# A change to a kernel

A Trainium2 kernel in Tile. Each change is traced through the code before it is run; then its result is given, and at the end why.

## The inputs

From the reference program:

~~~python
D_MODEL = 1024
BATCH = 1
SEQ = 1024
DEPTH = 1
N_META = 16
D_CONV = D_MODEL
CONV_WIDTH = 31
HG_HEADS = 8
HG_DK = 128
HG_DV = D_MODEL // HG_HEADS
D_HK = HG_HEADS * HG_DK
D_HV = HG_HEADS * HG_DV
CHUNK = 64
EPS = 1e-6
SPLIT_SIZES = (D_CONV, D_CONV, D_CONV, D_HK, D_HK, D_HV, D_HV, D_MODEL, D_MODEL)
D_IN = D_CONV * 3 + D_HK * 2 + D_HV * 2 + D_MODEL * 2
kernel_name = "hybrid_conformer_hgrn2_gated_block"
_first_inputs = setup_inputs
_narrow_inputs = setup_inputs
_drawn_inputs = setup_inputs
def setup_inputs(seed: int = 0) -> dict:
    key = jax.random.key(seed)
    ks = jax.random.split(key, 16)
    f32 = jnp.float32
    nrm = lambda k, shape, s: jax.random.normal(k, shape, f32) * s
    return {
        "x": nrm(ks[0], (BATCH, SEQ, D_MODEL), 1.0),
        "meta_tokens": nrm(ks[1], (N_META, D_MODEL), 1.0),
        "norm_g": 1.0 + nrm(ks[2], (DEPTH, D_MODEL), 0.02),
        "w_in": nrm(ks[3], (DEPTH, D_MODEL, D_IN), D_MODEL ** -0.5),
        "conv_w": nrm(ks[4], (DEPTH, CONV_WIDTH, D_CONV), CONV_WIDTH ** -0.5),
        "conv_b": nrm(ks[5], (DEPTH, D_CONV), 0.02),
        "ln_g": 1.0 + nrm(ks[6], (DEPTH, D_CONV), 0.02),
        "ln_b": nrm(ks[7], (DEPTH, D_CONV), 0.02),
        "w_conv_out": nrm(ks[8], (DEPTH, D_CONV, D_MODEL), D_CONV ** -0.5),
        "lb_logits": nrm(ks[9], (DEPTH + 1, D_HK), 0.5),
        "gnorm_g": 1.0 + nrm(ks[10], (DEPTH, D_HV), 0.02),
        "w_rec_out": nrm(ks[11], (DEPTH, D_HV, D_MODEL), D_HV ** -0.5),
        "w_out": nrm(ks[12], (DEPTH, D_MODEL, D_MODEL), D_MODEL ** -0.5),
        "final_g": 1.0 + nrm(ks[13], (D_MODEL,), 0.02),
    }
def setup_inputs(seed=0):
    import zlib
    import numpy as np
    out = dict(_first_inputs(seed))
    spreads = {}
    factors = {'norm_g': 5.198,
     'conv_b': 7.996,
     'ln_g': 8.0,
     'ln_b': 8.0,
     'lb_logits': 3.279,
     'gnorm_g': 8.0,
     'final_g': 2.742}
    for name, (base, spread) in spreads.items():
        noise = np.random.default_rng([zlib.crc32(name.encode()), seed]).standard_normal(out[name].shape)
        drawn = base * np.exp(spread * noise) if base else spread * noise
        out[name] = __import__('jax').numpy.asarray(drawn.astype(out[name].dtype))
    for name, factor in factors.items():
        out[name] = (out[name] * factor).astype(out[name].dtype)
    return out
def setup_inputs(seed=0):
    out = dict(_narrow_inputs(seed))
    wider = {'ln_g': 5.31, 'ln_b': 5.58, 'gnorm_g': 4.03, 'final_g': 3.09}
    for name, times in wider.items():
        mean = out[name].mean()
        out[name] = (mean + times * (out[name] - mean)).astype(out[name].dtype)
    return out
def setup_inputs(seed=0):
    import zlib
    import numpy as np
    out = dict(_drawn_inputs(seed))
    spreads = {}
    factors = {}
    for name, (base, spread) in spreads.items():
        noise = np.random.default_rng([zlib.crc32(name.encode()), seed]).standard_normal(out[name].shape)
        drawn = base * np.exp(spread * noise) if base else spread * noise
        out[name] = __import__('jax').numpy.asarray(drawn.astype(out[name].dtype))
    for name, factor in factors.items():
        out[name] = (out[name] * factor).astype(out[name].dtype)
    return out
~~~

## The kernel

This version passes the check below. Parts that the changes do not touch are left out, as marked.

~~~python
from contextlib import ExitStack
import concourse.bass as bass
import concourse.tile as tile
from concourse import mybir
from concourse.masks import make_identity
from concourse._compat import with_exitstack
F32 = mybir.dt.float32
F32R = mybir.dt.float32r
I32 = mybir.dt.int32
U8 = mybir.dt.uint8
AF = mybir.ActivationFunctionType
ALU = mybir.AluOpType
PSUM = bass.MemoryType.PSUM
P = 128
D = 1024
KT = 8
T = 1024
NM = 16
L = T + NM
LH = 528
LX = 2 * LH
NC = 8
EPS = 1e-6
TAPS = 31
MAGIC = 1597463007.0
FB = ((0, 264, 0), (264, 264, 264), (LH + NM, 256, LH), (LH + NM + 256, 256, LH + 256))
RB = ((NM, 512, 0), (LH + NM, 512, 512))
RB0 = ((0, 512, 0), (512, 512, 512))
# ... lines 29 to 37 stand in the diff
@with_exitstack
def hybrid_kernel(ctx: ExitStack, tc: tile.TileContext, xT, xtok, wv, wp, wro, wco, wout, prm, fg, msk, out):
    nc = tc.nc
    act, dve, pe = nc.scalar, nc.vector, nc.tensor
    const = ctx.enter_context(tc.tile_pool(name="const", bufs=1))
    big = ctx.enter_context(tc.tile_pool(name="big", bufs=SLOTS))
# ... lines 44 to 46 left out
    dram = ctx.enter_context(tc.tile_pool(name="dram", bufs=1, space=bass.MemoryType.DRAM))
    first = ExitStack()
    qx = first.enter_context(tc.tile_pool(name="qx", bufs=2))
    wpool = first.enter_context(tc.tile_pool(name="wpool", bufs=3))
    def tok(c):
        return NM + c * P + (NM if c >= 4 else 0)
    def slot(name, n=LX, dt=F32, parts=P):
        return big.tile([parts, n], dt, name=name, tag="s")
    def mm_bank():
        return pmm.tile([P, 512], F32, name="mm", tag="mm")
    def hg_bank():
# ... lines 58 to 74 left out
    dve.tensor_tensor(out=lbe, in0=lbl.rearrange("p (a k) -> p a k", a=2),
                      in1=lbm.unsqueeze(1).broadcast_to([P, 2, KT]), op=ALU.subtract)
    act.activation(out=lbe, in_=lbe, func=AF.Exp)
    lbs = const.tile([P, KT], F32, name="lbs")
    dve.tensor_tensor(out=lbs, in0=lbe[:, 0, :], in1=lbe[:, 1, :], op=ALU.add)
# ... lines 80 to 83 left out
    dve.tensor_scalar(out=oml, in0=lb, scalar1=-1.0, scalar2=1.0, op0=ALU.mult, op1=ALU.add)
    def rsqrt(out_ap, ms, n, tag):
        h = small.tile([P, n], F32, name=f"rh_{tag}", tag=f"rh{n}")
        dve.tensor_scalar(out=h, in0=ms, scalar1=0.5, scalar2=None, op0=ALU.mult)
        y = small.tile([P, n], F32, name=f"ry_{tag}", tag=f"ry{n}")
        dve.tensor_scalar(out=y.bitcast(I32), in0=ms.bitcast(I32), scalar1=-0.5, scalar2=MAGIC,
                          op0=ALU.mult, op1=ALU.add)
        t = small.tile([P, n], F32, name=f"rt_{tag}", tag=f"rt{n}")
        for it in range(3):
            dve.tensor_tensor(out=t, in0=y, in1=y, op=ALU.mult)
            dve.tensor_tensor(out=t, in0=t, in1=h, op=ALU.mult)
# ... lines 95 to 100 stand in the diff
        tc.add_manual_dep(ins.ins, mark.ins.name,
                          mybir.DependencyInfo(mybir.DependencyClass.NoSync, mybir.DependencyReason.DATA),
                          reason="prefetch distance")
    def in_order(ld):
        if first_loads:
            gated(ld, first_loads[0])
        first_loads[:] = [ld]
    def split(src, hi, lo):
        act.copy(out=hi, in_=src)
        dve.tensor_tensor(out=lo, in0=src, in1=hi.bitcast(F32), op=ALU.subtract)
    def split_dma(src, hi, lo):
        act.copy(out=hi, in_=src)
        act.activation(out=lo, in_=hi.bitcast(F32), func=AF.Copy, scale=-1.0)
        nc.gpsimd.dma_start(out=lo, in_=src, accum_op=ALU.add)
    def load_w(src, n=KT * P, chain=False, cuts=None, then=None):
        raw = wpool.tile([P, n], F32, name="wraw", tag="wraw", bufs=2)
        hi = wpool.tile([P, n], F32R, name="whi", tag="whi", bufs=3)
        lo = wpool.tile([P, n], F32R, name="wlo", tag="wlo", bufs=3)
        cuts = cuts or (0, n)
        for o0, o1 in zip(cuts, cuts[1:]):
            ld = nc.sync.dma_start(out=raw[:, o0:o1], in_=src[:, o0:o1])
# ... lines 122 to 125 left out
            (split if chain else split_dma)(raw[:, o0:o1], hi[:, o0:o1], lo[:, o0:o1])
# ... lines 127 to 129 left out
        return hi, lo
# ... lines 131 to 133 left out
    def load_x(k):
        x = slot(f"x{k}")
        hi = slot(f"xhi{k}", dt=F32R)
        lo = slot(f"xlo{k}", dt=F32R)
        xs.append(x)
        xhi.append(hi)
        xlo.append(lo)
        cuts = (0, NM + 2 * P, LX) if k == 0 else (0, LX)
        for p0, p1 in zip(cuts, cuts[1:]):
            in_order(nc.sync.dma_start(out=x[:, p0:p1], in_=xT[:, k, p0:p1]))
        for p0, p1 in zip(cuts, cuts[1:]):
            act.activation(out=hi[:, p0:p1], in_=x[:, p0:p1], func=AF.Copy, scale=norm_g[:, k:k + 1])
            dve.scalar_tensor_tensor(out=lo[:, p0:p1], in0=x[:, p0:p1], scalar=norm_g[:, k:k + 1],
                                     in1=hi[:, p0:p1].bitcast(F32), op0=ALU.mult, op1=ALU.subtract)
    w_v0.append(load_w(wv[0, 0], chain=True, cuts=(0, 256, KT * P), then=lambda: load_x(0)))
    for k in range(KT):
# ... lines 150 to 155 left out
        else:
            sq = slot("sq")
            act.activation(out=sq, in_=xs[k], func=AF.Square)
            dve.tensor_tensor(out=s2, in0=s2, in1=sq, op=ALU.add)
    vmm = []
    def v_mm(ps, k, c, ws, hi, lo, pair, first, last, shared):
        whi, wlo = (w[:, (k % 4) * 256:(k % 4 + 1) * 256] for w in ws[k // 4])
        kw = {"skip_group_check": True} if shared else {}
        if c < NC:
            p0 = tok(c)
            a, b = hi[k][:, p0:p0 + P], lo[k][:, p0:p0 + P]
            pe.matmul(ps, lhsT=a, rhs=whi, start=first, stop=False, **kw)
            pe.matmul(ps, lhsT=a, rhs=wlo, start=False, stop=False, **kw)
            mm = pe.matmul(ps, lhsT=b, rhs=whi, start=False, stop=last, **kw)
        else:
            pe.matmul(ps[0:2 * NM], lhsT=pair[k], rhs=whi, start=first, stop=False, **kw)
            mm = pe.matmul(ps[0:NM], lhsT=hi[k][:, 0:NM], rhs=wlo, start=False, stop=last, **kw)
        vmm[:] = [mm]
    vm = slot("vm", D, parts=2 * NM)
    def meta_pair(hi, lo, name):
        t = const.tile([P, 2, NM], F32R, name=name)
        nc.gpsimd.tensor_copy(out=t[:, 0, :], in_=hi[:, 0:NM].bitcast(F32))
        nc.gpsimd.tensor_copy(out=t[:, 1, :], in_=lo[:, 0:NM].bitcast(F32))
        return t.rearrange("p a n -> p (a n)")
    vt = [None] * NC
    w_v1 = [load_w(wv[1, a], chain=True) for a in range(2)]
    xpair = [meta_pair(xhi[k], xlo[k], f"xpair{k}") for k in range(KT)]
    v0_banks = [mm_bank() for _ in range(4)] + [hg_bank()]
# ... lines 184 to 189 left out
    pb = hg_bank()
    for c in range(NC):
# ... lines 192 to 195 left out
    dve.tensor_scalar(out=ms[:, 0:8], in0=pb[:, 0:8], scalar1=EPS, scalar2=None, op0=ALU.add)
    dve.tensor_scalar(out=ms[0:2 * NM, 8:9], in0=pb[0:2 * NM, 8:9], scalar1=EPS, scalar2=None, op0=ALU.add)
    rtok = const.tile([P, 9], F32, name="rtok")
    rsqrt(rtok, ms, 9, "x")
    def diag_tok(r):
        dg = slot("diag", T)
# ... lines 202 to 206 left out
    def bcast_tok(dg):
        res = []
        for b in range(2):
            ps = hg_bank()
# ... lines 211 to 213 left out
    unit = [0.0]
    def v_evac(q, c, ps, scaled):
        n = P if c < NC else 2 * NM
        for a in range(2):
            src = ps[0:n, a * P:(a + 1) * P]
            h = 2 * q + a
            dst = vt[h][:, c * P:(c + 1) * P] if c < NC else vm[:, h * P:(h + 1) * P]
            if scaled:
                act.activation(out=dst, in_=src, func=AF.Copy, scale=rtok[0:n, c:c + 1])
            else:
                act.copy(out=dst, in_=src)
    for a in range(2):
        vt[a] = slot(f"v{a}", T)
    for c in range(9):
        v_evac(0, c, v0_banks[c // 2][:, (c % 2) * 256:(c % 2 + 1) * 256], True)
    def v_quarter(q, ws, hi, lo, pair, scaled):
        for a in range(2):
            vt[2 * q + a] = slot(f"v{2 * q + a}", T)
        for c in range(9):
            ps = hg_bank() if scaled and c < 2 else mm_bank()
            for k in range(KT):
                v_mm(ps[:, 0:256], k, c, ws, hi, lo, pair, k == 0, k == KT - 1, False)
                unit[0] = 0.33 if c < NC else 0.22
                yield
            v_evac(q, c, ps, scaled)
    v1 = v_quarter(1, w_v1, xhi, xlo, xpair, True)
    for _ in range(16):
# ... lines 241 to 244 left out
    pb2 = hg_bank()
    gated(pe.matmul(pb2[:, 0:NM], lhsT=ones[0:NM, :], rhs=dgm, start=True, stop=True), vmm[0])
    act.copy(out=rbc[:, 0:NM], in_=pb2[:, 0:NM])
    for b, ps in enumerate(bcast_tok(diag_tok(rtok[:, 0:8]))):
        act.copy(out=rbc[:, b * LH + NM:(b + 1) * LH], in_=ps)
        if b == 0:
            act.copy(out=rbc[:, LH:LH + NM], in_=ps[:, 512 - NM:512])
    def wslice(w, k):
        if isinstance(w, tuple):
            return w[k // 4][:, (k % 4) * P:(k % 4 + 1) * P]
        return w[:, k * P:(k + 1) * P]
    def project(w, xh, xl, blocks):
        whi, wlo = w
        for i, (o, n, dst) in enumerate(blocks):
            ps = mm_bank()
            for k in range(KT):
                a, b = wslice(whi, k), wslice(wlo, k)
                mm = pe.matmul(ps[:, 0:n], lhsT=a, rhs=xh[k][:, o:o + n], start=(k == 0), stop=False)
# ... lines 263 to 269 stand in the diff
            yield dst, n, ps
    oT_d = dram.tile([KT, P, T], F32, name="oT_d")
    TT = dve.tensor_tensor
    def halves(t, m):
        return t.rearrange("p (b two m) -> p b two m", two=2, m=m)
    def score(K, Qv, s0, s1, w):
        ps = hg_bank()
        for c in range(NC):
# ... lines 278 to 281 left out
        return ps[:, 0:48 * NC].rearrange("p (c x) -> p c x", x=48)
    def put(dst, off, data):
        n = 1
        for d in dst.shape[1:]:
            n *= d
        m = mk[:, off:off + n]
        if len(dst.shape) == 4:
            m = m.rearrange("p (a b c) -> p a b c", b=dst.shape[2], c=dst.shape[3])
        elif len(dst.shape) == 3:
            m = m.rearrange("p (a b) -> p a b", b=dst.shape[2])
        dve.copy_predicated(out=dst, mask=m, data=data)
# ... lines 293 to 296 left out
        TT(out=SP[:, :, 1], in0=Pv[:, :, 2], in1=Pv[:, :, 3], op=ALU.mult)
        TT(out=SP[:, :, 0], in0=Pv[:, :, 1], in1=SP[:, :, 1], op=ALU.mult)
        TT(out=Pn, in0=Pv[:, :, 0], in1=SP[:, :, 0], op=ALU.mult)
    def hgrn(j, Fg, K, QD):
# ... lines 301 to 303 left out
        at = slot("attn", T).rearrange("p (c t) -> p c t", c=NC)
        nc.gpsimd.memset(at, 0.0)
        ad = small.tile([P, NC, 32], F32, name="attnd")
        nc.gpsimd.memset(ad, 0.0)
        F2 = Fr.rearrange("p (j e) -> p e j", e=2)
        TT(out=QD[:, 2, :], in0=QD[:, 1, :], in1=F2[:, 1, :], op=M)
        yield
# ... lines 311 to 319 left out
        TT(out=K2[:, 0, :], in0=K2[:, 0, :], in1=Fg.rearrange("p (j e) -> p e j", e=2)[:, 1, :], op=M)
        PA = slot("PA", L)
        P2 = PA[:, 0:520]
        TT(out=P2, in0=Fg.rearrange("p (j e) -> p e j", e=2)[:, 0, :],
           in1=Fg.rearrange("p (j e) -> p e j", e=2)[:, 1, :], op=M)
        P2v = PA[:, 8:520].rearrange("p (b i) -> p i b", i=4)
        TT(out=QX4[:, 2:7:4], in0=QX4[:, 4:6], in1=P2v[:, 1:3].unsqueeze(3).broadcast_to([P, 2, 128, 2]), op=M)
        TT(out=QX4[:, 3], in0=QX4[:, 6], in1=P2v[:, 1].unsqueeze(2).broadcast_to([P, 128, 2]), op=M)
# ... lines 328 to 330 left out
        yield
        p2 = score(Kr, QX, 1, 7, 8)
        QY = qx.tile([P, 7, 256], F32, name="QY", tag="qx")
        placed.add(j)
# ... lines 335 to 348 left out
        TT(out=K8, in0=K8, in1=SP.unsqueeze(3).broadcast_to([P, 130, 3, 2]), op=M)
        P8v = P8[:, 2:130].rearrange("p (b i) -> p i b", i=4)
        TT(out=QY4[:, 2:7:4], in0=QY4[:, 4:6], in1=P8v[:, 1:3].unsqueeze(3).broadcast_to([P, 2, 32, 8]), op=M)
        TT(out=QY4[:, 3], in0=QY4[:, 6], in1=P8v[:, 1].unsqueeze(2).broadcast_to([P, 32, 8]), op=M)
        pv = p2.rearrange("p c (s b e) -> p s c b e", s=6, e=2)
        adv = ad.rearrange("p c (b i e) -> p i c b e", i=4, e=2)
        for g0, g1, i0, off in ((0, 3, 1, 384), (3, 5, 2, 576), (5, 6, 3, 704)):
            n = g1 - g0
            dve.copy_predicated(out=adv[:, i0:i0 + n], data=pv[:, g0:g1],
                                mask=mk[:, off:off + 64 * n].rearrange("p (s c b e) -> p s c b e", s=n, c=NC, e=2))
        yield
        p3 = score(Kr, QY, 1, 7, 8)
        Q = slot("Q", T)
        Qt = Q.rearrange("p (b i u) -> p i b u", i=4, u=8)
        TT(out=Qt[:, 1:4], in0=QY4[:, 1:4],
           in1=P8v[:, 0].unsqueeze(1).unsqueeze(3).broadcast_to([P, 3, 32, 8]), op=M)
# ... lines 365 to 367 left out
        suffix(P8[:, 2:130].rearrange("p (b i) -> p b i", i=4), SP2, P32)
        K32 = Kr.rearrange("p (b j u) -> p b j u", j=4, u=8)[:, :, 0:3]
        TT(out=K32, in0=K32, in1=SP2.unsqueeze(3).broadcast_to([P, 32, 3, 8]), op=M)
        dve.tensor_scalar(out=K[:, 0:8], in0=K[:, 0:8], scalar1=P8[:, 1:2], scalar2=None, op0=M)
        for g0, g1, i0, off in ((0, 3, 1, 768), (3, 5, 2, 960), (5, 6, 3, 1088)):
# ... lines 373 to 378 stand in the diff
        for m in (32, 64):
            ps = hg_bank()
            if m == 32:
                for c in range(NC):
                    for hf in range(2):
# ... lines 384 to 386 left out
                for hf in range(2):
                    act.copy(out=at[hf * 64:hf * 64 + 32, :, hf * 64 + 32:hf * 64 + 64],
                             in_=ps[hf * 64:hf * 64 + 32, 0:256].rearrange("p (c t) -> p c t", c=NC))
            else:
                for c in range(NC):
# ... lines 392 to 394 left out
                act.copy(out=at[0:64, :, 64:128], in_=ps[0:64, :].rearrange("p (c t) -> p c t", c=NC))
            n = T // m
# ... lines 397 to 404 left out
            yield
        KTt = slot("KT", T)
        km = small.tile([P, 2, NM], F32, name="km")
        nc.gpsimd.tensor_copy(out=km, in_=K[:, 0:NM].unsqueeze(1).broadcast_to([P, 2, NM]))
        pk = [hg_bank(), hg_bank()]
        for c in range(NC):
            dst = pk[c // 4][:, (c % 4) * P:(c % 4 + 1) * P]
            if c < 7:
                pe.transpose(dst, Kr[:, c * P:(c + 1) * P], ident)
            else:
                pe.transpose(dst[0:2 * NM, :], km.rearrange("p a n -> p (a n)"), ident)
# ... lines 416 to 418 left out
        yield
        S = slot("S", T)
        pd = [hg_bank(), hg_bank()]
        dS = []
        for c in range(NC):
            dst = pd[c // 4][:, (c % 4) * P:(c % 4 + 1) * P]
            dS.append(dst)
            if c == 0:
                pe.matmul(dst, lhsT=KTt[0:2 * NM, 896:1024], rhs=vm[:, j * P:(j + 1) * P], start=True, stop=True)
            else:
                pe.matmul(dst, lhsT=KTt[:, (c - 1) * P:c * P], rhs=vt[j][:, (c - 1) * P:c * P],
                          start=True, stop=True)
        act.copy(out=S[:, 0:P], in_=dS[0])
        for c in range(1, NC):
            dve.scalar_tensor_tensor(out=S[:, c * P:(c + 1) * P], in0=S[:, (c - 1) * P:c * P],
                                     scalar=Pm[:, c - 1:c], in1=dS[c], op0=ALU.mult, op1=ALU.add)
        yield
        o_n = slot("on", T)
        ss = small.tile([P, NC], F32, name="ss")
        po = []
        for b in range(2):
            ps = hg_bank()
            po.append(ps)
            for c in range(4 * b, 4 * b + 4):
                dst = ps[:, (c % 4) * P:(c % 4 + 1) * P]
                pe.matmul(dst, lhsT=at[:, c, :], rhs=vt[j][:, c * P:(c + 1) * P], start=True, stop=False)
                pe.matmul(dst, lhsT=Q[:, c * P:(c + 1) * P], rhs=S[:, c * P:(c + 1) * P], start=False, stop=True)
# ... lines 446 to 449 left out
            yield
        mso = small.tile([P, NC], F32, name="mso")
        dve.tensor_scalar(out=mso, in0=ss, scalar1=1.0 / P, scalar2=EPS, op0=ALU.mult, op1=ALU.add)
        ro = small.tile([P, NC], F32, name="ro")
        rsqrt(ro, mso, NC, "o")
# ... lines 455 to 458 left out
        yield
        oT = slot("oT", T)
        for b in range(2):
            ps = hg_bank()
# ... lines 463 to 467 left out
    hh, hl, hpair = [], [], []
    h_d = dram.tile([KT, P, LX], F32, name="h_d")
    jobs = []
    def normalise():
        hs = []
        for k in range(KT + 1):
            if k < KT:
# ... lines 475 to 478 left out
                nc.gpsimd.dma_start(out=h_d[k], in_=h)
                hh.append(slot(f"hh{k}", dt=F32R))
                hl.append(slot(f"hl{k}", dt=F32R))
                act.copy(out=hh[k], in_=h)
            if k > 0:
# ... lines 484 to 489 stand in the diff
            Fg = slot("F", L)
            K = slot("K", L)
            for blk in project(w, hh, hl, FB):
                yield
                if blk is None:
# ... lines 495 to 498 left out
                dve.tensor_scalar(out=fs, in0=fs, scalar1=oml[:, j:j + 1], scalar2=lb[:, j:j + 1],
                                  op0=ALU.mult, op1=ALU.add)
                dve.tensor_scalar(out=K[:, o:o + n], in0=fs, scalar1=-1.0, scalar2=1.0,
                                  op0=ALU.mult, op1=ALU.add)
            head[j] = (Fg, K)
        return run
    def q_job(j):
        def run(w):
            while j > 0 and j - 1 not in placed:
                step(bg)
            QD = qx.tile([P, 3, 512], F32, name="QD", tag="qx")
            for blk in project(w, hh, hl, RB):
                yield
# ... lines 512 to 519 left out
            bg.append(hgrn(j, *head.pop(j), QD))
        return run
    def v_job(q):
        def run(ws):
            if not hpair:
                hpair.extend(meta_pair(hh[k], hl[k], f"hpair{k}") for k in range(KT))
            yield from v_quarter(q, ws, hh, hl, hpair, False)
        return run
    conv = [None] * KT
    csum = []
    glu = {}
    def conv_start(j, a):
        cj = slot(f"c{j}", T)
        conv[j] = cj
        dve.tensor_scalar(out=cj, in0=a[:, NM:L], scalar1=cw[:, j, TAPS - 1:TAPS], scalar2=conv_b[:, j:j + 1],
                          op0=ALU.mult, op1=ALU.add)
        cbg.append(conv_taps(j, a, cj))
    def gb_job(j):
        def run(w):
            sg = slot("glu", L)
            for blk in project(w, hh, hl, FB):
                yield
                if blk is None:
                    continue
                o, n, ps = blk
                act.activation(out=sg[:, o:o + n], in_=ps[:, 0:n], func=AF.Sigmoid)
            glu[j] = sg
        return run
    def ga_job(j):
        def run(w):
            a = glu.pop(j)
            for blk in project(w, hh, hl, FB):
                yield
                if blk is None:
                    continue
                o, n, ps = blk
                TT(out=a[:, o:o + n], in0=a[:, o:o + n], in1=ps[:, 0:n], op=ALU.mult)
            conv_start(j, a)
        return run
    def conv_taps(j, a, cj):
        for d in range(1, TAPS):
            p0 = max(NM, d)
            dst = cj[:, p0 - NM:T]
            dve.scalar_tensor_tensor(out=dst, in0=a[:, p0 - d:L - d], scalar=cw[:, j, TAPS - 1 - d:TAPS - d],
                                     in1=dst, op0=ALU.mult, op1=ALU.add)
            yield
        if j == 0:
            cs = slot("csum", T)
            nc.gpsimd.tensor_copy(out=cs, in_=cj)
            csum.append(cs)
        else:
            TT(out=csum[0], in0=csum[0], in1=cj, op=ALU.add)
        if j < NSPILL:
            nc.gpsimd.dma_start(out=c_d[j], in_=cj)
# ... lines 574 to 579 stand in the diff
                next(q[0])
                return True
            except StopIteration:
                q.pop(0)
        return False
    def drain(q):
        while step(q):
            pass
    def tick():
        count[0] += unit[0]
# ... lines 590 to 596 stand in the diff
        count[2] += unit[0]
        if count[2] >= SUM_GAP:
            count[2] = 0.0
            step(sbg)
    SECT = {"glu": (1, 0), "rec": (5, 7), "z": (2, 6)}
    sums = {kind: dram.tile([4, KT, P, 512], F32, name=f"sum_{kind}") for kind in SECT}
    def blk(kind, r, h, j0, j1):
# ... lines 604 to 611 stand in the diff
            batches.append((
                ((s[0], a[1, 0]), (s[2], a[1, 0]), (s[1], a[0, 0]), (s[3], a[0, 1])),
                ((s[0], a[1, 1]), (s[2], a[0, 0])),
                ((s[1], s[0]),),
                ((s[3], s[1]),)))
        for t in range(len(batches) + 3):
            for st in range(4):
# ... lines 619 to 637 stand in the diff
        nc.gpsimd.tensor_copy(out=mk[:, i * 576:(i + 1) * 576], in_=mf)
    nrm = normalise()
    for i, _ in enumerate(v1):
        if i % 6 == 0:
            next(nrm, None)
    for _ in nrm:
        pass
    def execute(job):
        fn, w = job
        for _ in fn(w):
            tick()
    pending = None
    for srcs, fn in jobs:
        ws = [load_w(s) for s in srcs]
        if pending is not None:
# ... lines 653 to 700 stand in the diff
        return hh[k + 4][:, 0:LH], hl[k + 4][:, 0:LH]
    def b22(k):
        return hh[k + 4][:, LH:LX], hl[k + 4][:, LH:LX]
    def t7(k):
        return hh[k][:, LH:LX], hl[k][:, LH:LX]
    def tcomb(i):
        return lambda k: (tt[i][k][:, 0], tt[i][k][:, 1])
    parity = [0]
# ... lines 709 to 715 stand in the diff
        def product(i, ps, mov, start=True):
            whi, wlo = take(m0 + i)
            for c, (o, n) in enumerate(cols):
                for k in range(4):
                    a, b = whi[:, k * P:(k + 1) * P], wlo[:, k * P:(k + 1) * P]
                    xh, xl = (m[:, o:o + n] for m in mov(k))
                    mm = pe.matmul(ps[c], lhsT=a, rhs=xh, start=start and k == 0, stop=False, skip_group_check=True)
                    if i == 0 and c == 0 and k == 0:
                        marks.append(mm)
                    pe.matmul(ps[c], lhsT=a, rhs=xl, start=False, stop=False, skip_group_check=True)
                    pe.matmul(ps[c], lhsT=b, rhs=xh, start=False, stop=k == 3, skip_group_check=True)
                    unit[0] = 3 * n / 2400.0
                    yield
        def banks():
            return [alloc[c]()[:, 0:n] for c, (o, n) in enumerate(cols)]
# ... lines 731 to 733 left out
        yield from product(0, X, b11)
# ... lines 735 to 738 left out
        yield from product(1, W, tcomb(6))
        for c in C:
            TT(out=v[c], in0=v[c], in1=W[c], op=ALU.subtract)
        yield from product(2, X, b21, False)
# ... lines 743 to 745 left out
        yield from product(3, Y, t7)
        w = tmp()
        for c in C:
            TT(out=w[c], in0=v[c], in1=Y[c], op=ALU.add)
        Z = banks()
        yield from product(4, Z, tcomb(5))
        for c in C:
            TT(out=w[c], in0=w[c], in1=Z[c], op=ALU.add)
            put(3, c, w[c])
        yield from product(5, Y, tcomb(4), False)
        u = tmp()
        for c in C:
            TT(out=u[c], in0=v[c], in1=Y[c], op=ALU.add)
            put(2, c, u[c])
        yield from product(6, Z, b22, False)
        for c in C:
# ... lines 762 to 768 stand in the diff
    grec_d = dram.tile([KT, P, T], F32, name="grec_d")
    def glu_unit(j):
        def run(m0):
            a = slot("glu", L)
            neg = {}
            def put(q, c, src):
                if q < 2:
                    if q == 0:
                        dst = a[:, c * 264:(c + 1) * 264]
                    else:
                        dst = a[:, LH:LH + 248] if c == 0 else a[:, LH + 248:L]
                        src = src[:, NM:264] if c == 0 else src
                    act.activation(out=dst, in_=src, func=AF.Sigmoid)
                    if q == 1:
                        low = neg[c][:, NM:264] if c == 0 else neg[c]
                        dve.scalar_tensor_tensor(out=dst, in0=low, scalar=-1.0, in1=dst, op0=ALU.mult, op1=ALU.mult)
                elif q == 2:
                    dst = a[:, c * 264:(c + 1) * 264]
                    dve.scalar_tensor_tensor(out=dst, in0=src, scalar=-1.0, in1=dst, op0=ALU.mult, op1=ALU.mult)
                else:
                    neg[c] = src
            yield from strassen(m0, ((0, 264), (264, 264)), put)
            conv_start(j, a)
        return run
    def gate_unit(dst1, dst2, j, with_o):
        def run(m0):
            if with_o:
                oT = slot("oT2", T)
                gated(nc.sync.dma_start(out=oT, in_=oT_d[j]), marks[-1])
            def put(q, c, src):
                b = slice((q % 2) * 512, (q % 2 + 1) * 512)
                if q < 2:
                    dst = work("g1") if q == 0 else src
# ... lines 802 to 808 stand in the diff
                    act.activation(out=src, in_=src, func=AF.Sigmoid, scale=-1.0)
                    nc.scalar.dma_start(out=dst2[j][:, b], in_=src)
            yield from strassen(m0, ((NM, 512),), put)
        return run
    def add_pair(kind, j, fn):
        units.append((len(pieces), fn))
# ... lines 815 to 820 stand in the diff
            pieces.extend([src[:, 0:512], src[:, 512:1024]])
    def take_tile(m):
        a, b = take(m), take(m + 1)
        return (a[0], b[0]), (a[1], b[1])
# ... lines 825 to 834 stand in the diff
        for j in range(NSPILL):
            cj = slot(f"cr{j}", T)
            gated(nc.gpsimd.dma_start(out=cj, in_=c_d[j]), marks[-1])
            conv[j] = cj
    def ro_evac(j, o, n, ps, sm):
        TT(out=sm[o // 512], in0=sm[o // 512], in1=ps, op=ALU.mult)
        nc.gpsimd.dma_start(out=grec_d[j][:, o:o + n], in_=sm[o // 512])
    def load_halves(src, name):
        res = []
        for b in range(2):
            t = work(name)
# ... lines 846 to 871 stand in the diff
            w = take_tile(m0)
            sm = load_halves(gmr_d[j], "gr")
            for blk in project(w, rh, rl, RB0):
                yield
                if blk is not None:
                    o, n, ps = blk
                    ro_evac(j, o, n, ps, sm)
# ... lines 879 to 881 left out
    def ln_stats():
        s = csum.pop()
        pm = []
        for b in range(2):
            ps = hg_bank()
            pe.matmul(ps, lhsT=inv, rhs=s[:, b * 512:(b + 1) * 512], start=True, stop=True)
            pm.append(ps)
        vs = slot("vs", T)
        for j in range(KT):
            for b in range(2):
                cb = conv[j][:, b * 512:(b + 1) * 512]
                TT(out=cb, in0=cb, in1=pm[b], op=ALU.subtract)
            if j == 0:
                act.activation(out=vs, in_=conv[j], func=AF.Square)
            else:
                sq = slot("lsq", T)
                act.activation(out=sq, in_=conv[j], func=AF.Square)
                TT(out=vs, in0=vs, in1=sq, op=ALU.add)
        lnr.append(vs)
    def ln_var():
        vs = lnr.pop()
        pv = hg_bank()
        for c in range(NC):
            pe.matmul(pv[:, c:c + 1], lhsT=vs[:, c * P:(c + 1) * P], rhs=inv[:, 0:1], start=True, stop=True)
        mv = const.tile([P, NC], F32, name="mv")
        dve.tensor_scalar(out=mv, in0=pv[:, 0:NC], scalar1=EPS, scalar2=None, op0=ALU.add)
        rv = const.tile([P, NC], F32, name="rv")
        rsqrt(rv, mv, NC, "ln")
# ... lines 910 to 912 left out
    def ln_apply():
        pr = lnr
        for j in range(KT):
            for b in range(2):
                cb = conv[j][:, b * 512:(b + 1) * 512]
# ... lines 918 to 924 stand in the diff
            ch.append(hi)
            cl.append(lo)
    mh, ml = [], []
    def co_unit(j):
        def run(m0):
            w = take_tile(m0)
            sm = load_halves(gmc_d[j], "gc")
            gr = load_halves(grec_d[j], "gd")
            hi = slot(f"mh{j}", T, F32R)
            lo = slot(f"ml{j}", T, F32R)
            for blk in project(w, ch, cl, RB0):
                yield
# ... lines 937 to 939 left out
                b, bs = o // 512, slice(o, o + n)
                TT(out=sm[b], in0=sm[b], in1=ps, op=ALU.mult)
                TT(out=gr[b], in0=gr[b], in1=sm[b], op=ALU.add)
                split(gr[b], hi[:, bs], lo[:, bs])
            mh.append(hi)
            ml.append(lo)
        return run
    def simple(fn):
        def run(m0):
            fn()
# ... lines 950 to 972 stand in the diff
        if j == LN_AT + 3:
            add_plain([], simple(ln_var))
        if j == LN_AT + 4:
            add_plain([], simple(ln_bcast))
# ... lines 977 to 984 stand in the diff
    fgt = slot("fgt", T)
    gated(nc.sync.dma_start(out=fgt, in_=fg), marks[-2])
    wo = []
    for k in range(KT):
        if k < 3:
            his, los = [[half(n, n, 7, F32R) for _ in range(2)] for n in ("wh", "wl")]
# ... lines 991 to 997 stand in the diff
    def out_mm(ps, c, bs, k):
        a, l = mh[k][:, c * P:(c + 1) * P], ml[k][:, c * P:(c + 1) * P]
        b, o = bs.start // 512, bs.start % 512
        whi, wlo = (w[b][:, o:o + bs.stop - bs.start] for w in wo[k])
        pe.matmul(ps, lhsT=a, rhs=whi, start=(k == 0), stop=False)
        pe.matmul(ps, lhsT=a, rhs=wlo, start=False, stop=False)
        pe.matmul(ps, lhsT=l, rhs=whi, start=False, stop=(k == KT - 1))
    xt, yj, fs = {}, {}, {}
    halves2 = (slice(0, 512), slice(512, 1024))
    def residual(ps, c, b, bs):
        TT(out=xt[c][:, bs], in0=xt[c][:, bs], in1=ps, op=ALU.add)
        act.activation(out=yj[c][:, bs], in_=xt[c][:, bs], func=AF.Square, accum_out=fs[c][:, b:b + 1])
        if c == NC - 1:
            TT(out=xt[c][:, bs], in0=xt[c][:, bs], in1=fgt[:, bs], op=ALU.mult)
    def finish(c):
        fm = small.tile([P, 1], F32, name="fm")
        TT(out=fm, in0=fs[c][:, 0:1], in1=fs[c][:, 1:2], op=ALU.add)
        if c == NC - 1:
            TT(out=fm, in0=fm, in1=fs[c][:, 2:3], op=ALU.add)
        dve.tensor_scalar(out=fm, in0=fm, scalar1=1.0 / D, scalar2=EPS, op0=ALU.mult, op1=ALU.add)
        fr = small.tile([P, 1], F32, name="fr")
        rsqrt(fr, fm, 1, "f")
        for b in range(2):
            bs = slice(b * 512, (b + 1) * 512)
            if c < NC - 1:
                dve.scalar_tensor_tensor(out=yj[c][:, bs], in0=xt[c][:, bs], scalar=fr, in1=fgt[:, bs],
                                         op0=ALU.mult, op1=ALU.mult)
            else:
                dve.tensor_scalar(out=yj[c][:, bs], in0=xt[c][:, bs], scalar1=fr, scalar2=None, op0=ALU.mult)
            nc.sync.dma_start(out=out[c * P:(c + 1) * P, bs], in_=yj[c][:, bs])
    for c in range(NC):
        xt[c] = slot("xt", D)
        gated(nc.gpsimd.dma_start(out=xt[c], in_=xtok[c * P:(c + 1) * P, :]), marks[-1])
# ... lines 1031 to 1034 left out
        if c == 1:
            ps = {(e, b): mm_bank() for e in range(2) for b in range(2)}
# ... lines 1037 to 1045 left out
        pieces = halves2 if c < NC - 1 else (slice(0, 512), slice(512, 768), slice(768, 1024))
        for b, bs in enumerate(pieces):
            ps = hg_bank() if c % 4 < 2 or b == 0 else mm_bank()
            ps = ps[:, 0:bs.stop - bs.start]
            for k in range(KT):
                out_mm(ps, c, bs, k)
            residual(ps, c, b, bs)
        finish(c)
def block_masks():
    import numpy as np
    s = (np.arange(P) % 32).reshape(P, 1, 1, 1, 1)
    c = np.zeros((1, 1, NC, 1, 1), int)
# ... lines 1058 to 1062 left out
    for js in ((0, 0, 0), (1, 2), (1,)):
        q = np.array(js).reshape(1, len(js), 1, 1, 1)
        parts.append((s // 2 == 4 * b + q + c + z))
    for js in ((0, 0, 0), (1, 2), (1,)):
        q = np.array(js).reshape(1, 1, len(js), 1)
        parts.append(s[..., 0] // 8 == q + np.zeros((1, NC, 1, 8), int))
    return np.concatenate([p.reshape(P, -1) for p in parts], axis=1).astype(np.float32)
def kernel(x, meta_tokens, norm_g, w_in, conv_w, conv_b, ln_g, ln_b, w_conv_out,
# ... lines 1071 to 1081 left out
    def col(v):
        return A(v).reshape(KT, P).T
# ... lines 1084 to 1086 left out
    arrays = {
        "xT": np.concatenate([full[:LH], full[LH - NM:]], axis=0).T.reshape(KT, P, LX).transpose(1, 0, 2),
        "xtok": x0,
        "wv": wi.reshape(2, 4, P, 4, 256).transpose(3, 0, 2, 1, 4).reshape(4, 2, P, 1024),
        "wp": others,
        "wro": tiles(A(w_rec_out)[0]),
        "wco": tiles(A(w_conv_out)[0]),
        "wout": A(w_out)[0].reshape(KT, P, D),
        "prm": np.concatenate(
            [col(v[0]) for v in (norm_g, conv_b, ln_g, ln_b, gnorm_g)]
            + [col(A(lb_logits)[0]), col(A(lb_logits)[1]),
               cw.T.reshape(KT, P, TAPS).transpose(1, 0, 2).reshape(P, KT * TAPS)], axis=1),
# ... lines 1099 to 1103 left out
    for name, a in arrays.items():
        a = np.ascontiguousarray(a)
        feed[f"in_{name}_dram"] = a
        aps.append(nc.dram_tensor(f"in_{name}_dram", a.shape, mybir.dt.from_np(a.dtype), kind="ExternalInput").ap())
# ... lines 1108 to 1112 left out
~~~

## The check

Each version is built for the chip and then run in the instruction-level simulator with its race detector on. The run must end, and the outputs must be finite and agree with the reference within bounds. A version can fail by a data race, a semaphore race, a deadlock, NaN or inf, wrong values, a read of memory that it has not written, or a refusal by the build. The simulator fills memory that was never written with NaN and refuses most reads of bytes that still belong to an earlier tile. Tile gives a tile its slot at its first write; tiles of one tag take their slots in the order in which the code first writes them, while other ready work may be reordered; a deadlock over slots is found when the kernel is built.

## Change 1, to the kernel above

~~~diff
--- before.py
+++ after.py
@@ -29,9 +29,10 @@
 SLOTS = 35
 NSPILL = 6
 HG_GAP = 1.85
-CONV_RATE = 0.57
-SUM_GAP = 3.6
-GLU_OVER = 15
+CONV_RATE = 0.6
+SUM_GAP = 2.6
+GLU_OVER = 14
+EARLY_RATE = 0.36
 LN_AT = 3
 LOADS_AHEAD = 7
 SPLITS_AHEAD = 5
@@ -95,6 +96,7 @@
             dve.scalar_tensor_tensor(out=out_ap if it == 2 else y, in0=t, scalar=1.5, in1=y,
                                      op0=ALU.subtract, op1=ALU.mult, reverse0=(it == 2))
     marks = []
+    last = []
     early = []
     first_loads = []
     def gated(ins, mark):
@@ -263,7 +265,7 @@
                 if i == 0 and k == 0:
                     marks.append(mm)
                 pe.matmul(ps[:, 0:n], lhsT=a, rhs=xl[k][:, o:o + n], start=False, stop=False)
-                pe.matmul(ps[:, 0:n], lhsT=b, rhs=xh[k][:, o:o + n], start=False, stop=(k == KT - 1))
+                last[:] = [pe.matmul(ps[:, 0:n], lhsT=b, rhs=xh[k][:, o:o + n], start=False, stop=(k == KT - 1))]
                 unit[0] = 3 * n / 2400.0
                 if k < KT - 1:
                     yield None
@@ -373,6 +375,7 @@
             put(ad[:, :, 8 * i0:8 * (i0 + g1 - g0)], off, p3[:, :, 8 * g0:8 * g1])
         for i in range(4):
             act.copy(out=at[32 * i:32 * i + 32, :, 32 * i:32 * i + 32], in_=ad[32 * i:32 * i + 32])
+        passed.add(j)
         yield
         off = 128
         Pm = P32
@@ -484,6 +487,7 @@
                 TT(out=hl[k - 1], in0=hs[k - 1], in1=hh[k - 1].bitcast(F32), op=ALU.subtract)
             yield
     head = {}
+    passed = set()
     placed = set()
     def f_job(j):
         def run(w):
@@ -574,6 +578,7 @@
         yield
     bg, cbg = [], []
     count = [0.0, 0.0, 0.0]
+    rate = [EARLY_RATE]
     def step(q):
         while q:
             try:
@@ -590,7 +595,7 @@
         if count[0] >= HG_GAP:
             count[0] = 0.0
             step(bg)
-        count[1] += CONV_RATE * unit[0]
+        count[1] += rate[0] * unit[0]
         while count[1] >= 1.0:
             count[1] -= 1.0
             step(cbg)
@@ -604,8 +609,8 @@
         return wp[SECT[kind][r], j0:j1, :, h * 512:(h + 1) * 512].rearrange("j p n -> p j n")
     def weight_sums():
         batches = []
-        for kind, j0, j1 in (("rec", 0, 2), ("glu", 1, 3), ("rec", 2, 4), ("glu", 3, 5), ("rec", 4, 6),
-                             ("glu", 5, 8), ("rec", 6, 8), ("z", 0, 2), ("z", 2, 4),
+        for kind, j0, j1 in (("rec", 0, 2), ("rec", 2, 4), ("glu", 2, 4), ("rec", 4, 6), ("glu", 4, 6),
+                             ("rec", 6, 8), ("glu", 6, 8), ("z", 0, 2), ("z", 2, 4),
                              ("z", 4, 6), ("z", 6, 8)):
             s = [sums[kind][i, j0:j1].rearrange("j p n -> p j n") for i in range(4)]
             a = {(r, h): blk(kind, r, h, j0, j1) for r in range(2) for h in range(2)}
@@ -619,19 +624,46 @@
                 if 0 <= t - st < len(batches):
                     for dst, src in batches[t - st][st]:
                         if st == 0:
-                            nc.sync.dma_start(out=dst, in_=src)
+                            gated(nc.sync.dma_start(out=dst, in_=src), last[0])
                         else:
-                            nc.gpsimd.dma_start(out=dst, in_=src, accum_op=ALU.add)
+                            gated(nc.gpsimd.dma_start(out=dst, in_=src, accum_op=ALU.add), last[0])
                         yield
     sbg = [weight_sums()]
+    tt = {4: [], 5: [], 6: []}
+    def h_sums():
+        for k in range(4):
+            ha, hb = slot("ha"), slot("hb")
+            gated(nc.sync.dma_start(out=ha, in_=h_d[k]), last[0])
+            gated(nc.sync.dma_start(out=hb, in_=h_d[k + 4]), last[0])
+            b1, b2 = ha[:, 0:LH], ha[:, LH:LX]
+            b3, b4 = hb[:, 0:LH], hb[:, LH:LX]
+            TT(out=b1, in0=b1, in1=b2, op=ALU.subtract)
+            TT(out=b4, in0=b1, in1=b4, op=ALU.add)
+            TT(out=b3, in0=b4, in1=b3, op=ALU.subtract)
+            for i, src in ((6, b4), (5, b1), (4, b3)):
+                t = slot(f"t{i}_{k}", dt=F32R).rearrange("p (a n) -> p a n", a=2)
+                split_dma(src, t[:, 0], t[:, 1])
+                tt[i].append(t)
+            yield
+    def h_last():
+        for k in range(4):
+            t = slot("t7")
+            nc.sync.dma_start(out=t[:, 0:LH], in_=h_d[k][:, LH:LX])
+            nc.sync.dma_start(out=t[:, LH:LX], in_=h_d[k + 4][:, LH:LX])
+            TT(out=t[:, 0:LH], in0=t[:, LH:LX], in1=t[:, 0:LH], op=ALU.subtract)
+            split_dma(t[:, 0:LH], hh[k][:, LH:LX], hl[k][:, LH:LX])
     for j in range(NC):
         jobs.append(([wp[4, j]], f_job(j)))
         jobs.append(([wp[3, j]], q_job(j)))
         if j in (1, 3):
             q = j // 2 + 2
             jobs.append(([wv[q, 0], wv[q, 1]], v_job(q)))
-    jobs.append(([wp[1, 0]], gb_job(0)))
-    jobs.append(([wp[0, 0]], ga_job(0)))
+        if j == 4:
+            jobs.append(([wp[1, 0]], gb_job(0)))
+            jobs.append(([wp[0, 0]], ga_job(0)))
+    jobs.append(([], lambda w: h_sums()))
+    jobs.append(([wp[1, 1]], gb_job(1)))
+    jobs.append(([wp[0, 1]], ga_job(1)))
     for i in range(2):
         mf = slot("mf", 576)
         nc.gpsimd.dma_start(out=mf, in_=msk[:, i * 576:(i + 1) * 576])
@@ -653,48 +685,33 @@
             execute(pending)
         pending = (fn, ws[0] if len(ws) == 1 else ws)
     execute(pending)
-    drain(bg)
+    while NC - 1 not in passed:
+        step(bg)
     drain(sbg)
     first.close()
+    rate[0] = CONV_RATE
     hp = ctx.enter_context(tc.tile_pool(name="hp", bufs=6, reuse_waits="tile"))
     def half(name, tag, bufs, dt=F32):
         return hp.tile([P, 512], dt, name=name, tag=tag, bufs=bufs)
     def work(name="e"):
-        return half(name, "e", 6)
+        return half(name, "e", 7)
     units, pieces = [], []
     raws, splits = [], []
+    on_dve = set()
     def take(m):
         while len(raws) < min(m + LOADS_AHEAD, len(pieces)):
-            raw = half("wr", "wr", 6)
+            raw = half("wr", "wr", 5)
             nc.sync.dma_start(out=raw, in_=pieces[len(raws)])
             raws.append(raw)
         while len(splits) < min(m + SPLITS_AHEAD, len(pieces)):
             hi = half("wh", "wh", 7, F32R)
             lo = half("wl", "wl", 7, F32R)
-            split_dma(raws[len(splits)], hi, lo)
+            (split if len(splits) in on_dve else split_dma)(raws[len(splits)], hi, lo)
             raws[len(splits)] = None
             splits.append((hi, lo))
         w = splits[m]
         splits[m] = None
         return w
-    tt = {4: [], 5: [], 6: []}
-    def h_sums():
-        for k in range(4):
-            ha, hb = slot("ha"), slot("hb")
-            nc.sync.dma_start(out=ha, in_=h_d[k])
-            nc.sync.dma_start(out=hb, in_=h_d[k + 4])
-            t56 = slot("t56").rearrange("p (a n) -> p a n", a=2)
-            t74 = slot("t74").rearrange("p (a n) -> p a n", a=2)
-            b11, b12, b21, b22 = ha[:, 0:LH], ha[:, LH:LX], hb[:, 0:LH], hb[:, LH:LX]
-            TT(out=t56[:, 0], in0=b11, in1=b12, op=ALU.subtract)
-            TT(out=t56[:, 1], in0=t56[:, 0], in1=b22, op=ALU.add)
-            TT(out=t74[:, 0], in0=b22, in1=b12, op=ALU.subtract)
-            TT(out=t74[:, 1], in0=t56[:, 1], in1=b21, op=ALU.subtract)
-            for i, src in ((6, t56[:, 1]), (5, t56[:, 0]), (4, t74[:, 1])):
-                t = slot(f"t{i}_{k}", dt=F32R).rearrange("p (a n) -> p a n", a=2)
-                split_dma(src, t[:, 0], t[:, 1])
-                tt[i].append(t)
-            split_dma(t74[:, 0], hh[k][:, LH:LX], hl[k][:, LH:LX])
     def b11(k):
         return hh[k][:, 0:LH], hl[k][:, 0:LH]
     def b21(k):
@@ -709,7 +726,7 @@
     def strassen(m0, cols, put):
         if len(cols) == 1:
             parity[0] ^= 1
-            alloc = [(mm_bank, hg_bank)[parity[0]]]
+            alloc = [(mm_bank, hg_bank)[parity[0] if not bg else 0]]
         else:
             alloc = [mm_bank, hg_bank]
         C = range(len(cols))
@@ -762,7 +779,8 @@
             TT(out=v[c], in0=v[c], in1=Z[c], op=ALU.add)
             put(1, c, v[c])
     c_d = dram.tile([KT, P, T], F32, name="c_d")
-    rec_d = dram.tile([KT, P, T], F32, name="rec_d")
+    rh_d = dram.tile([KT, P, T], F32, name="rh_d")
+    rl_d = dram.tile([KT, P, T], F32, name="rl_d")
     gmr_d = dram.tile([KT, P, T], F32, name="gmr_d")
     sz_d = dram.tile([KT, P, T], F32, name="sz_d")
     gmc_d = dram.tile([KT, P, T], F32, name="gmc_d")
@@ -802,7 +820,10 @@
                     act.activation(out=dst, in_=src, func=AF.Silu)
                     if with_o:
                         TT(out=dst, in0=dst, in1=oT[:, b], op=ALU.mult)
-                        nc.sync.dma_start(out=dst1[j][:, b], in_=dst)
+                        hi, lo = half("eh", "e", 7, F32R), half("el", "e", 7, F32R)
+                        split(dst, hi, lo)
+                        nc.scalar.dma_start(out=rh_d[j][:, b], in_=hi.bitcast(F32))
+                        nc.sync.dma_start(out=rl_d[j][:, b], in_=lo.bitcast(F32))
                     else:
                         nc.scalar.dma_start(out=dst1[j][:, b], in_=dst)
                 else:
@@ -815,6 +836,7 @@
         a = {(r, h): wp[SECT[kind][r], j][:, h * 512:(h + 1) * 512] for r in range(2) for h in range(2)}
         s = [sums[kind][i, j] for i in range(4)]
         pieces.extend([a[0, 0], s[1], a[0, 1], s[2], s[0], a[1, 1], s[3]])
+        on_dve.update(len(pieces) - i for i in ((2, 6) if kind == "rec" else (4,)))
     def add_plain(srcs, fn):
         units.append((len(pieces), fn))
         for src in srcs:
@@ -825,10 +847,9 @@
     rh, rl = [], []
     def rec_reload():
         for k in range(KT):
-            r = slot(f"r{k}", T)
-            nc.sync.dma_start(out=r, in_=rec_d[k])
             hi, lo = slot(f"rh{k}", T, F32R), slot(f"rl{k}", T, F32R)
-            split_dma(r, hi, lo)
+            nc.gpsimd.dma_start(out=hi, in_=rh_d[k])
+            nc.gpsimd.dma_start(out=lo, in_=rl_d[k])
             rh.append(hi)
             rl.append(lo)
     def c_reload():
@@ -846,26 +867,26 @@
             gated(nc.sync.dma_start(out=t, in_=src[:, b * 512:(b + 1) * 512]), marks[-1])
             res.append(t)
         return res
-    def ro_first(j0):
+    def ro_first(js):
         def run(m0):
-            ws = [take_tile(m0), take_tile(m0 + 2)]
-            sm = [load_halves(gmr_d[j0], "gr"), load_halves(gmr_d[j0 + 1], "gr")]
-            ps = [[mm_bank() for b in range(2)] for e in range(2)]
+            ws = [take_tile(m0 + 2 * i) for i in range(len(js))]
+            sm = [load_halves(gmr_d[j], "gr") for j in js]
+            ps = [[(mm_bank if i < 2 else hg_bank)() for b in range(2)] for i in range(len(js))]
             for k in range(KT):
-                for e in range(2):
-                    a, l = (wslice(w, k) for w in ws[e])
+                for i in range(len(js)):
+                    a, l = (wslice(w, k) for w in ws[i])
                     for b in range(2):
                         bs = slice(b * 512, (b + 1) * 512)
-                        mm = pe.matmul(ps[e][b], lhsT=a, rhs=rh[k][:, bs], start=k == 0, stop=False)
-                        if k == 0 and e == 0 and b == 0:
+                        mm = pe.matmul(ps[i][b], lhsT=a, rhs=rh[k][:, bs], start=k == 0, stop=False)
+                        if k == 0 and i == 0 and b == 0:
                             marks.append(mm)
-                        pe.matmul(ps[e][b], lhsT=a, rhs=rl[k][:, bs], start=False, stop=False)
-                        pe.matmul(ps[e][b], lhsT=l, rhs=rh[k][:, bs], start=False, stop=k == KT - 1)
+                        pe.matmul(ps[i][b], lhsT=l, rhs=rh[k][:, bs], start=False, stop=False)
+                        pe.matmul(ps[i][b], lhsT=a, rhs=rl[k][:, bs], start=False, stop=k == KT - 1)
                         unit[0] = 0.64
                         yield
-            for e in range(2):
+            for i, j in enumerate(js):
                 for b in range(2):
-                    ro_evac(j0 + e, b * 512, 512, ps[e][b], sm[e])
+                    ro_evac(j, b * 512, 512, ps[i][b], sm[i])
         return run
     def ro_unit(j):
         def run(m0):
@@ -918,7 +939,7 @@
                 TT(out=cb, in0=cb, in1=pr[b], op=ALU.mult)
             act.activation(out=conv[j], in_=conv[j], func=AF.Silu, scale=ln_g[:, j:j + 1], bias=ln_b[:, j:j + 1])
             sz = slot("sz", T)
-            gated(nc.gpsimd.dma_start(out=sz, in_=sz_d[j]), marks[-2])
+            nc.gpsimd.dma_start(out=sz, in_=sz_d[j])
             TT(out=sz, in0=sz, in1=conv[j], op=ALU.mult)
             hi, lo = slot(f"ch{j}", T, F32R), slot(f"cl{j}", T, F32R)
             split(sz, hi, lo)
@@ -950,23 +971,23 @@
             yield
         return run
     order = []
-    nglu = 1
+    nglu = 2
     for i in range(16):
         order.append(("rec", i) if i < 8 else ("z", i - 8))
-        if (i + 1) * 7 // GLU_OVER >= nglu and nglu < KT:
+        if (i + 1) * 6 // GLU_OVER >= nglu - 1 and nglu < KT:
             order.append(("glu", nglu))
             nglu += 1
     for kind, j in order:
         if kind == "glu":
             add_pair(kind, j, glu_unit(j))
         elif kind == "rec":
-            add_pair(kind, j, gate_unit(rec_d, gmr_d, j, True))
+            add_pair(kind, j, gate_unit(None, gmr_d, j, True))
         else:
             add_pair(kind, j, gate_unit(sz_d, gmc_d, j, False))
     add_plain([], simple(rec_reload))
-    add_plain([wro[0], wro[1]], ro_first(0))
+    add_plain([wro[0], wro[1], wro[2]], ro_first((0, 1, 2)))
     add_plain([], simple(c_reload))
-    for j in range(2, KT):
+    for j in range(3, KT):
         if j == LN_AT:
             add_plain([], simple(lambda: drain(cbg)))
             add_plain([], simple(ln_stats))
@@ -977,8 +998,9 @@
             add_plain([], simple(ln_apply))
         add_plain([wro[j]], ro_unit(j))
     for j in range(KT):
+        on_dve.update((len(pieces), len(pieces) + 1))
         add_plain([wco[j]], co_unit(j))
-    h_sums()
+    h_last()
     for m0, fn in units:
         for _ in fn(m0):
             tick()
@@ -991,7 +1013,7 @@
         else:
             his, los = [[t[:, 0:512], t[:, 512:1024]] for t in (slot(f"woh{k}", D, F32R), slot(f"wol{k}", D, F32R))]
         for b in range(2):
-            raw = half("wr", "wr", 6)
+            raw = half("wr", "wr", 5)
             gated(nc.sync.dma_start(out=raw, in_=wout[k][:, b * 512:(b + 1) * 512]), marks[-3])
             split(raw, his[b], los[b])
         wo.append((his, los))
~~~

### Trace

1. Hunks in order.
- Constants: pacing values change; `EARLY_RATE` is new.
- `last`: holds the newest `project` matmul, used for NoSync gating.
- `passed.add(j)` in `hgrn`, after the `at` copies.
- `rate`: pacing of `cbg`.
- `weight_sums`: glu batches become 2–4, 4–6, 6–8; DMAs gated on `last[0]`.
- `h_sums`: moved into the job list, in place on `ha`, `hb` (tag "s"); `h_last` is new and writes the second halves of `hh[k]`, `hl[k]`.
- Jobs: `gb_job(0)`/`ga_job(0)` after j=4; plain glu 1 at the end.
- `drain(bg)` becomes a loop on `passed`; `first.close()` follows.
- `hp` tags: "e" 6→7, "wr" 6→5; `on_dve` selects `split`.
- `strassen`: "mm" banks while `bg` is non-empty.
- `rec_d` becomes `rh_d`, `rl_d`; `gate_unit` splits and stores; `rec_reload` loads both.
- `ro_first`: three tiles, four "mm" and two hg banks.
- `sz` load ungated; `order` loop; `ro_unit` from 3; `h_last()` call; final "wr".

2. Is `last[0]` set before use? `step(sbg)` first runs from `tick`, called from `execute`. The first job is `f_job(0)`: `project` sets `last[:]` before `yield None` at k=0. The edges point from later-traced DMAs back to an earlier matmul, so they form no cycle.

3. Is `c_d` defined at its first use? `conv_taps` reads `c_d[j]` after 30 yields, and `c_d` is created only after `first.close()`. If `cbg` passes 30 steps in the first phase, tracing raises an error.
- `step(cbg)` on an empty queue discards the credit, so counting starts at `conv_start(0)`, the end of `ga_job(0)`.
- FB job: `unit` is 0.33 for n=264 and 0.32 for n=256. Each block yields 8 times, giving 8×(0.33+0.33+0.32+0.32)=10.4.
- RB job: 16×0.64=10.24.
- Remaining jobs: f5–f7, gb1, ga1 give 52.0; q5–q7 give 30.72; `h_sums` yields 4 times at 0.64, giving 2.56. Total 85.28, times 0.36 is 30.70.
- The carried `count[1]` decides 30 or 31 steps. Step 31 is the one that executes the `c_d[0]` store.
- Carry: before conv start, f0–f4, gb0 and ga0 give 72.8, q0–q4 give 51.2, and two v jobs give 2×(64×0.33+8×0.22)=45.76. Total 169.76, times 0.36 is 61.11, so the carry is 0.11.
- 0.11+30.70=30.81, so 30 steps: d=1..30, and the generator rests at its last tap yield. `ga_job(1)` appends `conv_taps(1)` after its last tick. The store is traced in the second phase, with `c_d` defined. The margin is 0.19 of a step, and the consumer bodies of `f_job`/`q_job` are partly left out.

4. Does `first.close()` cut a live `qx` tile? `hgrn(7)` uses `QD`, `QX`, `QY`. The last printed `QY4` read builds `Qt`, before `passed.add(j)`. After it the printed lines use `Q`, `K`, `at`, `vt`, `vm`, `Pm`, from `big` or `small`. Lines 384–386, 392–394 and 397–404 are left out. The loop ends, since `bg` runs in order up to `hgrn(7)`.

5. Is `oT_d[7]` written before `gate_unit` reads it? `hgrn(7)` has at most eight steps left: m=32, m=64, `KTt`, `S`, two output halves, `on`, `oT`. A rec unit ticks 28 times at 0.64, and `HG_GAP` 1.85 fires every third tick, about 9 steps. `hgrn(7)` finishes within rec 0 or early rec 1, far before rec 7 is traced.

6. Do `hgrn` hg banks collide with strassen? rec 0 starts with `bg` non-empty, so index 0 gives `mm_bank`. Banks X, W, Y, Z number four, and `v0_banks` shows four live "mm" banks. If `bg` is still non-empty at rec 1, it also takes "mm". `order` decides when glu first needs hg banks.

7. `order`: the condition is (i+1)·6//14 ≥ nglu−1. i=2: 1≥1, glu2. i=4: 2, glu3. i=6: 3, glu4. i=9: 60//14=4, glu5. i=11: 72//14=5, glu6. i=13: 6, glu7. All of 2..7 appear, matching the glu sums batches; 0 and 1 come from plain jobs. glu2 follows three rec units, after `bg` is empty. The rec and z sums cover 0–8, and `drain(sbg)` precedes their reads.

8. `h_sums` algebra, with A=b11, B=b12, C=b21, E=b22. `b1`=A−B equals old t5. `b4`=(A−B)+E equals old t6. `b3`=`b4`−C equals old t4. The pairs (6,b4), (5,b1), (4,b3) agree. `ha` and `hb` are fully loaded from `h_d`, which `normalise` wrote, and all operands start at partition 0. `h_last` computes `t[LH:]−t[0:LH]` = E−B, the old t7. It overwrites `hh[k][:, LH:LX]` after gb1/ga1 are traced, so their reads precede it as write-after-read dependencies. `hgrn` does not read `hh`.

9. Tag "s", 35 slots, at `h_sums`. `hh`/`hl` take 16. The twelve `tt` tiles bring 28. conv0 holds `c0` and its `a`: 30. `vm` and `vt[7]` bring 32, with `vt[6]` if `hgrn(6)` lingers. `hgrn(7)` holds `F`, `K`, `attn`, `PA` and later `Q`; `ha`, `hb` are transient.
- At k=0 only `ha`, `hb` and three `tt` are needed: 16+2+5+2 (vm, v7)+F7, K7, attn = 28 plus `hgrn(6)` remnants.
- At k=3: 16+2+12+2 (`ha`, `hb`)+2+F, K, attn, PA = 38 if all were live together.
- `PA` is written later in trace order. `bg` steps once per three ticks, so during the four `h_sums` ticks it advances once or twice.
- If `bg` is on `hgrn(7)`'s first step: 16+2+12+2+2+F, K, attn = 37 at k=3's last `t`. `hb` must stay until `t4_3` is written, and that write needs a slot.

10. Recount of step 9 at `t4_3`. Live: `hh`/`hl` 16; `tt` 12; `hb` (its `b3` is the source) 1; `ha` is released after (5,b1), so 0; `a0`, `c0` 2; `vm`, `v7` 2; `F7`, `K7` 2. Total 35. With `attn` of head 7 written, or any tile of `hgrn(6)` still held, the count is 36.
- `bg` pace: per head f+q gives 48 ticks; 32 ticks at about 0.33 fire every 6 (5 steps), 16 at 0.64 every 3 (5 steps). That is about 10 steps against about 12 yields per head, and `q_job` catches up only to `placed`.
- q7 forces `placed` of 6, then gives 5 steps: `p3`, m=32, m=64, `KTt`, `S` roughly. So `hgrn(6)` is near its output stage during `h_sums`, holding `attn`, `Q`, `S`, `v6`.
- The remaining `hgrn(6)` steps need `on` and `oT`. `on` is allocated in the step traced during `h_sums`; its reads of `attn`, `Q`, `v6`, `S` are matmuls that need no slot, so those four release without waiting. `on` itself is released only after the `pe.transpose` calls for `oT` have read it, which may follow `t4_3`. That gives 36 if `on` is first written before `t4_3`; those lines (446–449 and 455–458) are left out, and `rsqrt` precedes normalising, so the write plausibly comes later. The count closes at 35 only narrowly, and gb1's `glu` tile then takes the slot of `hb`, with `on`, `oT`, `attn`, `PA` to follow.

11. After `t4_3`: `hb` frees, 34 live. `glu` (gb1) makes 35, held until conv1 ends. `a0` frees only after tap 30, ordinary in-place vector work already traced only by the end of ga1. `on` or `oT` of head 6 is written during gb1 and needs slot 36. `F7`, `K7`, `v7`, `vm` await `hgrn(7)`, which needs `attn`. `a0`'s taps need no slot, but they depend only on `a0` and `c0`, so the scheduler can run all 30 and free one slot. Then `on` takes it. `c0` frees after the `csum` copy, a later slot write. `glu` frees only after `c1`. If `on` precedes `glu` the same total arises at `oT`; afterwards `hgrn(7)` needs `attn`, `PA`, `Q` beside `glu`: 33+1+3=37 less `F7`, 36.

12. Remaining places. `ro_first` takes pieces m0..m0+5; `take(m0+5)` splits up to m0+9, needing ten "wh" tiles against 7; the six in use finish without the later ones, so those wait and proceed. The gpsimd loads into float32r are casts on the engine the Trainium skill, "DMA: Bandwidth & Descriptors", requires. `hp` size is unchanged.

13. Values, ordering and operands close. The count in step 11 exceeds 35 slots of tag "s", with releases depending on later first writes. It rests on partly omitted lifetimes and is over by one. Forecast: a slot deadlock found at build.

Verdict before the run: it deadlocks (chance of passing: 42 in 100).

### Result

The version deadlocked.

~~~text
DeadlockException: Deadlock detected!
Tile Q_5434 (needed by I-5436, InstTensorCopy from kernel.py::367) is waiting for a slot of tag 's' of pool 'big' (bufs=35); all of that tag's slots are held by K_4660, PA_5302, attn_5230, c0_3949, glu_5242, hh0_582, hh1_606, hh2_634, hh3_662, hh4_690, hh5_715, hh6_743, hh7_771, hl0_583, hl1_607, hl2_635, hl3_663, hl4_691, hl5_716, hl6_744, hl7_772, t4_0_5134, t4_1_5173, t4_2_5192, t4_3_5212, t5_0_5130, t5_1_5169, t5_2_5188, t5_3_5208, t6_0_5126, t6_1_5165, t6_2_5184, t6_3_5204, v7_2727, vm_191.
If the tiles on a line above must be live at the same time, raise bufs= for their tag or give some of them another tag.
  line 1131, in kernel: with tile.TileContext(nc) as tc:
~~~

## Trying a fix

Step 11 found it: beside `glu_5242`, head 7 holds `K_4660`, `PA_5302` and `attn_5230`, and `Q_5434` is the 36th tile. The other 31 are `hh`/`hl`, twelve sums, `c0_3949`, `v7_2727` and `vm_191`. The sums must start after head 7 ends.

~~~diff
--- before.py
+++ after.py
@@ -632,4 +632,5 @@
     tt = {4: [], 5: [], 6: []}
     def h_sums():
+        drain(bg)
         for k in range(4):
             ha, hb = slot("ha"), slot("hb")
@@ -662,7 +663,7 @@
             jobs.append(([wp[1, 0]], gb_job(0)))
             jobs.append(([wp[0, 0]], ga_job(0)))
-    jobs.append(([], lambda w: h_sums()))
     jobs.append(([wp[1, 1]], gb_job(1)))
     jobs.append(([wp[0, 1]], ga_job(1)))
+    jobs.append(([], lambda w: h_sums()))
     for i in range(2):
         mf = slot("mf", 576)
~~~

Head 7 is traced whole before the sums, so `vm`, `v7` and its own tiles free independently. At `t4_3` the count is 16+12+2 plus `c0`, `a1`, `c1`, or 33. The four `h_sums` ticks now carry 0.32, so `conv_taps(0)` stays further from `c_d`. The second phase, with `hp`, the `rh_d` casts and omitted temporaries, is still unproved and may hide another fault. Chance of passing: 77 in 100.

The patched version passed the check.

The run confirms that the order of the patch fits 35 slots; it was not run on a chip. It cures the fault, but `drain(bg)` gives up head 7's overlap with `rec` 0, and the sums no longer overlap `gb_job(1)` and `ga_job(1)`. "must start after head 7 ends" is too strong: other slot savings could serve. No run tested `drain(bg)` without the move. 33 is an upper count: `ha` can already be free at `t4_3`.

## Why change 1 failed

The rule comes from the code and the check: tag "s" has `SLOTS = 35`, and tiles take slots in the order of their first writes. A holder whose last reader waits, directly or through other work, for a blocked first write cannot give its slot back. In the kernel before the change, `drain(bg)` ran before `h_sums()`, so every tile of `hgrn(7)` took its slot before any `tt` tile did. The patched version restores that order.

On a chip. The build stops while the instructions are being ordered, so no program exists and nothing reaches a chip.

The trace in hindsight. Step 11's last sentence decided it: "33+1+3=37 less `F7`, 36" gives the message's holders plus `Q`.

Step 11 is false in "`on` or `oT` of head 6 is written during gb1 and needs slot 36": `attn_5230` precedes `glu_5242`, and `bg` runs in order, so `hgrn(6)` was fully traced before gb1. The close of step 10 is false for the same reason: `on` and `oT` of head 6 and `attn` of head 7 are traced before `glu`, so they do not follow it. Step 11's "the same total arises at `oT`" is false too: without `glu`, its 33 tiles plus `on` and `oT` make 35. `attn_5230` lies between `t4_3_5212` and `glu_5242`, so `hgrn(7)` began at the fourth `h_sums` tick. At most one earlier step of `bg` fell in those ticks.

Steps 3, 4, 10 and 11 rested on left-out lines; step 10's position of `hgrn(6)` was a guess.

The first result settles step 3's outcome (tracing passed `c_d`) and the question of step 10 (`t4_3` got its slot). The patched version passed, so step 12's ten "wh" tiles do not deadlock, and no second fault showed.

To carry over. When long-lived tiles of a shared tag are moved ahead of work that still takes slots of that tag, such as a background generator that is not yet drained, count the tag's live tiles at each later `slot` call. For every holder, check whether its last reader waits for a tile of that tag that is first written later.
